# A change to a kernel

A Trainium2 kernel in raw Bass. Each change is traced through the code before it is run; then its result is given, and at the end why.

## The inputs

From the reference program:

~~~python
D_MODEL = 2048
BATCH = 1
SEQ = 256
DEPTH = 2
GRID_W = 64
CTX_LEN = 256
ROPE_THETA = 10000.0
Q_BLOCK = 128
LN_EPS = 1e-6
RMS_EPS = 1e-6
A_HEADS = 8
A_Q_LORA = 768
A_KV_LORA = 512
A_NOPE = 128
A_ROPE = 64
A_V = 128
A_SCALE = (A_NOPE + A_ROPE) ** -0.5
B_HEADS = 8
B_KV_HEADS = 2
B_GROUP = B_HEADS // B_KV_HEADS
B_HEAD_DIM = 128
B_SCALE = B_HEAD_DIM ** -0.5
A_WIDTH = A_HEADS * A_V
B_WIDTH = B_HEADS * B_HEAD_DIM
ATTN_WIDTH = A_WIDTH + B_WIDTH
ATTN_IN = A_Q_LORA + A_KV_LORA + A_ROPE + B_WIDTH + 2 * B_KV_HEADS * B_HEAD_DIM + ATTN_WIDTH
C_EXPAND = 2
C_WIDTH = C_EXPAND * D_MODEL
C_GROUPS = 16
C_GROUP_DIM = C_WIDTH // C_GROUPS
N_EVEN = (DEPTH + 1) // 2
N_ODD = DEPTH // 2
DEEPNORM_ALPHA = (2.0 * DEPTH) ** 0.25
DEEPNORM_BETA = (8.0 * DEPTH) ** -0.25
DEPTH_2 = 1
MIX_WIDTH = D_MODEL
HEAD_DIM = 128
DELTA_WIDTH = MIX_WIDTH // 2
N_DELTA_HEADS = DELTA_WIDTH // HEAD_DIM
DILATED_WIDTH = MIX_WIDTH - DELTA_WIDTH
N_BRANCH = 3
ATTN_BLOCK = 128
def setup_inputs(seed=0):
    out = dict(first_inputs(seed))
    for name, value in second_inputs(seed + 1).items():
        if name != "x":
            out[name + "_2"] = value
    return out
def setup_inputs(seed=0):
    import zlib
    import numpy as np
    out = dict(_drawn_inputs(seed))
    spreads = {}
    factors = {'ctx': 8.0,
     'c_ctx': 4.612,
     'ada_b': 8.0,
     'w_in_attn': 2.682,
     'wq_b': 8.0,
     'q_lora_norm': 8.0,
     'kv_lora_norm': 8.0,
     'wkv_b': 3.773,
     'q_norm_b': 8.0,
     'k_norm_b': 8.0,
     'norm_mix_w_2': 3.936,
     'delta_norm_w_2': 6.729,
     'norm_ffn_w_2': 11.956,
     'norm_final_w_2': 7.927}
    for name, (base, spread) in spreads.items():
        noise = np.random.default_rng([zlib.crc32(name.encode()), seed]).standard_normal(out[name].shape)
        drawn = base * np.exp(spread * noise) if base else spread * noise
        out[name] = __import__('jax').numpy.asarray(drawn.astype(out[name].dtype))
    for name, factor in factors.items():
        out[name] = (out[name] * factor).astype(out[name].dtype)
    return out
~~~

## The kernel

This version passes the check below. Parts that the changes do not touch are left out, as marked.

~~~python
from contextlib import ExitStack
import itertools
import math
import numpy as np
import concourse.bass as bass
from concourse import mybir
F32 = mybir.dt.float32
F32R = mybir.dt.float32r
I32 = mybir.dt.int32
ALU = mybir.AluOpType
ACT = mybir.ActivationFunctionType
AX = mybir.AxisListType
D = 2048
KT = 16
# ... lines 15 to 20 left out
SLAB = 53132
# ... lines 22 to 41 left out
    cols, at, n = {}, [], 0
# ... lines 43 to 49 left out
    return cols, np.ascontiguousarray(np.concatenate(at, axis=1))
def constants():
# ... lines 52 to 65 left out
    first = [("cosA", np.tile(ca, (2, 1))), ("sinA", sign * np.tile(sa, (2, 1))), ("cosB", cb), ("sinB", sign * sb)]
# ... lines 67 to 74 left out
    up = (p[:, None] <= p[None, :]).astype(np.float32)
# ... lines 76 to 87 left out
    return {"base": blocks(base), "first": blocks(first), "fft": blocks(fft), "dil": blocks(dil), "delta": blocks(delta)}
# ... lines 89 to 94 left out
class Linear:
    def __init__(self, name, w, kts, segs, outs, split, rows=0, roll=0, apart=None):
# ... lines 97 to 103 left out
        for i, (m, cols) in enumerate(outs):
# ... lines 105 to 109 left out
        self.us = []
MIXER = [("qkv", 2), ("qkv", 3), ("z", 0), ("z", 1), ("qkv", 0), ("qkv", 1), ("qkv", 4), ("qkv", 5)]
# ... lines 112 to 120 left out
def plan():
# ... lines 122 to 125 left out
    for b in range(8):
        add(("ada", b), ("ada_w", 0), KT, [(512 * b, 512)], [(128, 512)], split=False)
    w = ("w_in_attn", 0)
    add("cq", w, KT, [(0, 768)], full * 6)
    add("qb0", w, KT, [(1344, 512)], full * 4)
    add("ckv", w, KT, [(768, 512)], full * 8)
# ... lines 132 to 142 left out
    for half in range(2):
        for b in range(4):
            add(("fg", half, b), w, KT, [(4096 + 2048 * half + 512 * b, 512)], full * 4, apart="columns")
# ... lines 146 to 152 left out
            add(("d" + x, hf), w, KT, [(base + 1024 * br + 256 * hf, 256) for br in range(3)], full * 6)
    add("ab", w, KT, [(4096, 32)], [(32, T)])
    for name, b in MIXER:
        add((name, b), w, KT, [((3072 if name == "z" else 0) + 512 * b, 512)], full * 4)
    for b in range(4):
        add(("oM", b), ("w_out_2", 0), KT, [(512 * b, 512)], full * 4, roll=8)
    for half in range(2):
        for b in range(11 * half, 11 * half + 11):
            add(("ff", b), ("w_ffn_in_2", 0), KT, [(256 * b, 256), (5632 + 256 * b, 256)], full * 4)
# ... lines 162 to 173 stand in the diff
        if L.name == PAIR[0]:
            order += [(name, n) for n in range(L.n) for name in PAIR]
        elif L.name in (ATT_FIRST[0][0], OUT_FIRST[0][0]):
            order += ATT_FIRST if L.name == ATT_FIRST[0][0] else OUT_FIRST
        elif L.name not in begun and L.name not in (PAIR[1], ATT_FIRST[2][0], OUT_FIRST[2][0]):
            order += [(L.name, n) for n in range(L.n)]
    units = []
    for name, n in order:
        L = lin[name]
        L.us.append(len(units))
        assert len(L.us) == n + 1
        units.append((L, L.cuts[n], L.cuts[n + 1]))
    assert all(len(L.us) == L.n for L in ls)
    return lin, units, head
LIN, UNITS, HEAD = plan()
# ... lines 189 to 192 left out
def pack_units(inputs):
    out = np.empty(OFFSETS[-1], np.float32)
    for u, (L, k0, k1) in enumerate(UNITS):
# ... lines 196 to 201 left out
        if L.apart == "columns":
# ... lines 203 to 205 left out
def pack_later(inputs):
    w = np.asarray(inputs["ada_w"])
    out = np.empty((len(LATER), 8, 128, 1024), np.float32)
    for n, (layer, blk) in enumerate(LATER):
# ... lines 210 to 215 left out
def plan_later():
    steps, ends = {}, {}
    first, n = LIN["ckv"].us[0], 0
    last, fg = LIN[("oA", 2)].us[3], LIN[("fg", 0, 2)].us[0]
    credit = 0.0
    for u in range(first, len(UNITS)):
        if n == 128 or last < u < fg or (n == 96 and u < fg):
            continue
        credit += 96 / (last + 1 - first) if u < fg else 1.0
# ... lines 225 to 233 left out
    assert n == 128 and min(u for u, ns in steps.items() if 96 in ns) >= fg
    return steps, ends
LATER_STEPS, LATER_ENDS = plan_later()
RAW_OF = [u % 6 if u < len(HEAD) - 4 else (u + 2) % SLOTS for u in range(len(UNITS))]
SPLIT = list(itertools.accumulate((L.split for L, _, _ in UNITS), initial=0))
HIGH_OF = [(SPLIT[u] % (4 if u < len(HEAD) - 4 else HIGH)) if UNITS[u][0].split else None for u in range(len(UNITS))]
def before(of):
    last, out = {}, []
    for u, b in enumerate(of):
        out.append(last.get(b) if b is not None else None)
# ... lines 244 to 259 stand in the diff
    def restart(self):
        self.held = {}
    def up(self, sem, *names, by=1):
        self.held[sem] = self.held.get(sem, 0) + by
        for n in names:
            self.value[n] = (sem, self.held[sem])
        return self.handle(sem), by
    def now(self, sem):
        return self.handle(sem), self.held.get(sem, 0)
class Banks:
# ... lines 270 to 274 left out
    def claim(self, ring, name):
        i = self.turn.get(ring, 0)
        self.turn[ring] = i + 1
        b = ring[i % len(ring)]
        before = self.holds.get(b)
        self.holds[b] = name
        self.where[name] = b
        return b, before
# ... lines 283 to 288 stand in the diff
TAIL = (0, 1, 2, 3)
class Blank:
    def then_inc(self, sem, n):
        return self
    def wait_ge(self, sem, n):
        return self
    def dma_start(self, *a, **k):
        return self
# ... lines 297 to 330 left out
def under(first, rates, second):
    for n in rates:
        run_on(first, n)
        run_on(second)
        yield
def program(nc, a, out, cmaps):
    with ExitStack() as ctx:
        made = {}
        def sem(name):
            if name not in made:
                made[name] = ctx.enter_context(nc.semaphore(name))
            return made[name]
        base = -(-nc.sbuf_base // 32) * 32
        ctx.enter_context(nc.sbuf_tensor("slab", [128, SLAB], F32))
# ... lines 345 to 350 left out
        psum = [ctx.enter_context(nc.psum_tensor(f"bank{i}", [128, 512], F32)) for i in range(8)]
        tally, banks = Tally(sem), Banks()
        counting = [True]
        up, now = tally.up, tally.now
        def at(*name):
            if counting[0]:
                return None, 0
            s, v = tally.value[name]
            return sem(s), v
        def ps(*name):
            return psum[banks.where[name]]
        def claim(e, ring, *name):
            b, before = banks.claim(ring, name)
            if before is not None:
                e.wait_ge(*at("out", *before))
            return psum[b]
# ... lines 367 to 374 left out
        class Region:
# ... lines 376 to 385 left out
            def const(self, name):
                cols, width = cmaps[name]
                v = self.take(width)
                named = {k: v[:, c:c + n] for k, (c, n) in cols.items()}
# ... lines 390 to 410 left out
        end, K.at = K.at, acc_at
# ... lines 412 to 429 left out
        xt, ct = R.take(2, D), R.take(2, D)
        R.at = (R.size - UNIT) // 8 * 8
        raw.append((piece(R.base + R.at, UNIT, F32), piece(R.base + R.at, UNIT, F32R)))
        own = R.take(2, 2, 512)
        R.at = mark
        gate, gate_r = R.place(KT, T)
        (cq, cqr), (ckv, ckvr), kpe = R.place(6, T), R.place(4, 512), R.take(512)
# ... lines 437 to 442 left out
        qb, kb, vb = R.take(8, T), R.take(2, 512), R.take(4, T)
# ... lines 444 to 461 left out
        R.at = norm_at
        n1 = norm_place()
        R.at = 0
# ... lines 465 to 479 left out
        R.at = after_H
# ... lines 481 to 487 left out
        mark1, R.at = R.at, mix_at
        Pt, rt = [R.take(4, T)], [R.take(512)]
        assert R.at <= mix_at + 8 * T
        R.at = mark1
# ... lines 492 to 497 left out
        R.at = mark0
# ... lines 499 to 527 left out
        R.at = after_H
# ... lines 529 to 551 left out
        def first_unit(name):
            return LIN[name].us[0]
        att = [(h, qt) for h in list(range(8, 16)) + list(range(8)) for qt in range(2)]
        NATT = len(att)
        def sync_program(e):
            for u, (L, k0, k1) in enumerate(UNITS):
# ... lines 558 to 560 left out
                e.dma_start(unit_view(raw[RAW_OF[u]][0], u), src).then_inc(*up(f"w_slot{RAW_OF[u]}", ("landed", u), by=16))
            for b in (3, 0, 1, 2):
                e.wait_ge(*at("stored row", b))
                e.dma_start(out[0, 0:128, b * 512:(b + 1) * 512], osb[b]).then_inc(*up("out_dma", ("out stored", 0), by=16))
# ... lines 565 to 567 left out
        def pe_unit(e, name, n, held, operands, ready=None):
            L = LIN[name]
            u, k0, k1 = L.us[n], L.cuts[n], L.cuts[n + 1]
            e.wait_ge(*at("lo", u) if L.split else at("landed", u))
            sets = [(q, x) for q, members in enumerate(L.groups) for x in range(len(members))]
            steps = [(kt, q, x) for kt in range(k0, k1) for q, x in sets]
            by_output = n == L.n - 1 and name in ENDS
            if by_output:
                for kt in range(k0, k1):
                    for step in (ready(kt) if ready is not None else []):
                        e.wait_ge(*at(*step))
                steps = [(kt, q, x) for q, x in sets for kt in range(k0, k1)]
            for kt, q, x in steps:
                i, m, off, cols = L.groups[q][x]
                if not by_output and q + x == 0:
                    for step in (ready(kt) if ready is not None else []):
                        e.wait_ge(*at(*step))
                if kt == 0 and x == 0:
                    held[q] = claim(e, LINS, "lin", name, q)
                o = held[q][0:m, off:off + cols]
                first, last = kt == 0 and x == 0, kt == L.kts - 1
                if L.split:
                    hi = unit_cut(high[HIGH_OF[u]][1], u)[:, kt - k0, :]
                    lo = unit_cut(raw[RAW_OF[u]][1], u)[:, kt - k0, :]
                    mm(e, o, *operands(kt, i, hi, 0), first, False)
                    mm(e, o, *operands(kt, i, hi, 1), False, False)
                    ins = mm(e, o, *operands(kt, i, lo, 0), False, last)
                else:
                    w = unit_cut(raw[RAW_OF[u]][0], u)[:, kt - k0, :]
                    ins = mm(e, o, *operands(kt, i, w), first, last)
                names = [("ps", "lin", name, q)] if last and x == len(L.groups[q]) - 1 else []
                if (kt, q, x) == steps[-1]:
                    names.append(("used", u))
                if names:
                    ins.then_inc(*up("pe_linear", *names))
            for blk in LATER_ENDS.get(u, []):
                pe_later_end(e, blk, u)
        def pe_linear(e, name, operands, ready=None, side=None, rate=1):
            held = {}
            for n in range(LIN[name].n):
                pe_unit(e, name, n, held, operands, ready)
                run_on(side, rate[n] if isinstance(rate, list) else rate)
        def pe_pair(e, names, operands, ready):
            held = ({}, {})
            for n in range(LIN[names[0]].n):
                for x, name in enumerate(names):
                    pe_unit(e, name, n, held[x], operands, ready)
        def pe_later_end(e, n, u):
            o = claim(e, SIDE if u < LIN[("oA", 0)].us[0] else SIDE[0:2], "later", n)
            e.wait_ge(*at("later summed", 8 * n + 7))
            turn_four(e, o, lambda j: acc[n % 2][:, j * 128:(j + 1) * 128], "pe_ada", ("ps", "later", n))
        def turn_four(e, o, src, sem_name, *names):
            for j in range(4):
                ins = e.transpose(o[:, j * 128:(j + 1) * 128], src(j), ident)
            return ins.then_inc(*up(sem_name, *names))
        srcs = [ct[:, 0, :], ct[:, 1, :], xt[:, 0, :], xt[:, 1, :]]
        def pe_turn_x(e, tt, g0):
# ... lines 625 to 631 stand in the diff
            w = unit_cut(raw[RAW_OF[u]][0], u)
            if n == 0:
                held[blk] = claim(e, SIDE, "ada", blk)
            e.wait_ge(*at("landed", u))
            for kt in range(4):
                ins = mm(e, held[blk][32 * kt:32 * kt + 32, :], c32[:, 4 * n + kt, :], w[:, kt, :], n == 0, n == 3)
            ins.then_inc(*up("pe_linear", ("used", u), *([("ps", "ada", blk)] if n == 3 else [])))
        def pe_ada_turn(e, blk):
            o = claim(e, SIDE, "adaT", blk)
            e.wait_ge(*at("const base"))
            e.wait_ge(*at("out", "ada", blk))
            for i in range(4):
                ins = mm(e, o[:, 2 * i:2 * i + 2], mrow[:, i * 128:(i + 1) * 128], C["twice"], i == 0, True)
# ... lines 645 to 662 stand in the diff
                if i % 2 == 0:
                    yield
                e.wait_ge(*at("rms sq", name, i))
                mm(e, o[:, 0:n], ones, tmpA[i % 2][:, 0:n], i == 0, i == tiles - 1).then_inc(
                    *up("pe_norm", ("rms mm", name, i), ("ps", "rms", name)))
        def pe_norms_first(e):
            yield from pe_rms_cols(e, "cq", 6, T)
            yield
            yield
            yield from pe_rms_cols(e, "ckv", 4, 512)
            yield
            yield
        def pe_head_rstd(e, name, tiles, tmps):
            o = claim(e, SIDE, "hrs", name)
# ... lines 677 to 682 left out
        def pe_apply(e, name, slot, p, hs):
            e.wait_ge(*at("hrs", name))
            o = claim(e, SIDE, "apply", name, p)
            for x, h in enumerate(hs):
                ins = mm(e, o[:, x * T:(x + 1) * T], spread[0:40, h * 128:(h + 1) * 128], hrr[0:40, slot, :], x == 0, True)
            ins.then_inc(*up("pe_norm", ("ps", "apply", name, p)))
        def pe_qk(e):
            yield from pe_head_rstd(e, "qb", 8, tmpA)
            yield
            yield
            for p in range(5):
                if p < 4:
                    pe_apply(e, "qb", 0, p, (2 * p, 2 * p + 1))
# ... lines 696 to 704 left out
        def pe_attention(e):
            for i in range(NATT + 4):
                if i < NATT:
                    h, qt = att[i]
                    qq = slice(qt * 128, (qt + 1) * 128)
                    if h >= 8:
                        e.wait_ge(*at("roped", ("qb", (h - 8) // 2)))
                        e.wait_ge(*at("roped", ("kb", (h - 8) // 4)))
                        o = claim(e, SIDE, "sc", i)
                        ins = mm(e, o[:, :], qb[:, h - 8, qq], kb[:, (h - 8) // 4, :], True, True)
                    else:
# ... lines 716 to 718 left out
                        o = claim(e, SIDE, "sc", i)
# ... lines 720 to 724 left out
                if 0 <= j < NATT:
                    o = claim(e, SIDE, "tp", j)
# ... lines 727 to 730 left out
                if 0 <= j < NATT and j % 2 == 1:
                    h = att[j][0]
                    o = claim(e, SIDE, "tv", h)
# ... lines 734 to 744 left out
        def pe_norm_totals(e, name, Z):
            o = claim(e, SIDE[0:2], "totals", name)
            e.wait_ge(*at("factors", name))
            mm(e, o[:, 0:8], ones, Z["red"], True, True).then_inc(*up("pe_norm", ("ps", "totals", name)))
        def pe_sums(e, name, b, tmps, Z):
            for q in (2 * b, 2 * b + 1):
                if q == 0:
                    claim(e, (7,), "sums", name)
# ... lines 753 to 755 left out
                for j in range(2):
                    i = 2 * q + j
                    for t in range(2):
                        first, last = i + t == 0, i == KT - 1
                        e.wait_ge(*at(name, "in", i))
                        mm(e, o[:, 8 * t:8 * t + 4], X[:, i, t * 128:(t + 1) * 128], Z["cx"][:, i, :], first, last)
                        ins = mm(e, o[:, 8 * t + 4:8 * t + 6], tmps[q % 2][:, j * T + t * 128:j * T + (t + 1) * 128], Z["cq"][:, i, :],
# ... lines 763 to 765 left out
        def pe_square_sums(e, name, b, tmps):
            for q in (5,) if b == 2 else (6, 7):
                if q == 5:
                    claim(e, (7,), "sums", name)
# ... lines 770 to 779 left out
        def pe_rows(e, name, which, n, Z):
            o = claim(e, SIDE[0:2], "rows", name, which)
# ... lines 782 to 786 left out
        def pe_result(e, b):
            for tt in range(2):
                o = claim(e, SIDE[0:2], "fT", tt, b)
# ... lines 790 to 792 left out
        def plain(kt, i, w, y):
            return w[:, i * 128:(i + 1) * 128], HLT[y][:, kt, :]
        def both(kt, i, w, y):
# ... lines 796 to 1061 left out
        def pe_out_first(e, operands):
            held = {("oM", 0): {}, ("oM", 1): {}}
# ... lines 1064 to 1072 left out
        def tensor_program(e):
# ... lines 1074 to 1079 left out
            pe_linear(e, "kb", both, side=side, rate=2)
            attention = pe_attention(e)
            pe_linear(e, ("gate", 2), plain, side=side, rate=2)
            pe_linear(e, ("gate", 3), plain, side=side, rate=2)
            run_on(side, 99)
            pe_linear(e, ("gate", 0), plain, side=attention, rate=2)
            pe_linear(e, ("gate", 1), plain, side=attention, rate=2)
# ... lines 1087 to 1099 left out
            held = {("oA", 0): {}, ("oA", 1): {}}
            side = itertools.chain(pe_sums(e, "n1", 0, tmpA, n1), pe_sums(e, "n1", 1, tmpA, n1))
            for x, (name, n) in enumerate(ATT_FIRST):
                pe_unit(e, name, n, held[name], of_y, lambda kt: [("y split", (kt + 8) % 16 // 2)] if name[1] == 0 and kt % 2 == 0 else [])
# ... lines 1104 to 1174 left out
        def act_hi(e, upto):
            for u in range(ahead_act[0], min(upto + 1, len(UNITS))):
                if UNITS[u][0].split:
                    e.wait_ge(*at("landed", u))
                    if HIGH_BEFORE[u] is not None:
                        e.wait_ge(*at("used", HIGH_BEFORE[u]))
                    e.copy(unit_view(high[HIGH_OF[u]][1], u), unit_view(raw[RAW_OF[u]][0], u)).then_inc(*up("w_hi", ("hi", u)))
            ahead_act[0] = max(ahead_act[0], upto + 1)
        def act_pair(e, names):
            for n in range(LIN[names[0]].n):
                for name in names:
                    act_hi(e, LIN[name].us[n] + 2)
        def act_units(e, name, side=None, rate=1, upto=len(UNITS)):
            L = LIN[name]
            for n in range(L.n):
                if L.split:
                    act_hi(e, min(L.us[n] + 2, upto))
                run_on(side, rate[n] if isinstance(rate, list) else rate)
        def act_out(e, name, q, dst, src, *names):
            e.wait_ge(*at("ps", "lin", name, q))
            return e.copy(dst, src(ps("lin", name, q))).then_inc(*up("act_out", ("out", "lin", name, q), *names))
        whole = lambda b: b[:, :]
        pair = lambda b: two(b[:, :])
        def act_const(e, name, view):
            e.dma_start(view["all"], a["const_" + name]).then_inc(*up("const_" + name, ("const " + name,), by=16))
        def act_head(e):
            e.dma_start(col, a["columns"]).then_inc(*up("columns", ("columns",), by=16))
            for t in range(2):
                e.dma_start(xt[:, t, :], a["x"][0, t * 128:(t + 1) * 128, :]).then_inc(*up(f"x_in{t}", ("x landed", 2 + t), by=16))
            act_const(e, "base", C)
            e.wait_ge(*at("columns"))
            e.activation(cv[:, :, 0], V("c", 0, 16), ACT.Silu).then_inc(*up("act_head", ("cv0",)))
            e.activation(cv[:, :, 1], V("c_ctx", 0, 16), ACT.Silu).then_inc(*up("act_head", ("cv",)))
# ... lines 1208 to 1222 stand in the diff
            e.wait_ge(*at("ps", "ada", blk))
            e.copy(mrow, ps("ada", blk)[:, :]).then_inc(*up("act_head", ("out", "ada", blk)))
        def act_more_loads(e):
            act_const(e, "first", fc)
            for n, d in enumerate(("fwd", "bwd")):
                e.dma_start(alg[:, 8 * n:8 * n + 8], a[f"a_log_{d}_2"][0, :].partition_broadcast(128)).then_inc(
# ... lines 1229 to 1258 stand in the diff
            e.activation(rs[:, tt, :], mv[:, tt, 1:2], ACT.Sqrt, bias=eps).then_inc(*up("act_head", ("deviation", tt)))
        def act_normalise(e, tt):
            e.wait_ge(*at("scale", tt))
            e.activation(srcs[tt], srcs[tt], ACT.Identity, bias=nb[:, tt, :], scale=rs[:, tt, :]).then_inc(*up("act_head", ("normed", tt)))
        def act_turned(e, tt, g):
            e.wait_ge(*at("ps", "xh", tt, g))
            e.copy((HC, HL)[tt // 2][:, 4 * g:4 * g + 4, (tt % 2) * 128:(tt % 2 + 1) * 128], v4(ps("xh", tt, g)[:, :])).then_inc(
                *up("act_head", ("out", "xh", tt, g)))
        def act_h(e, q):
            e.wait_ge(*at("mod", 0, q))
            e.wait_ge(*at("mod", 0, 4 + q))
            e.wait_ge(*at("out", "xh", 3, 3))
            for x in range(4 * q, 4 * q + 4):
                v = HL[:, x, :]
                e.activation(v, v, ACT.Identity, bias=mod[0][:, x, 0:1], scale=mod[0][:, 16 + x, 0:1]).then_inc(*up("act_h"))
            e.wait_ge(*now("act_h"))
            e.copy(HLhi[:, 4 * q:4 * q + 4, :], HL[:, 4 * q:4 * q + 4, :]).then_inc(*up("act_h", ("h hi", q)))
        def act_hc(e, q):
            e.wait_ge(*at("ctx modulated", q))
            e.copy(HChi[:, 4 * q:4 * q + 4, :], HC[:, 4 * q:4 * q + 4, :]).then_inc(*up("act_h", ("hc hi", q)))
        def act_squares(e, kind, name, tiles, tmps, n):
            for i, v in enumerate(tiles):
# ... lines 1281 to 1285 left out
        def act_rms_cols(e, name, tiles, n, count):
            yield from act_squares(e, "rms", name, tiles, tmpA, n)
            e.wait_ge(*at("ps", "rms", name))
            if name == "ckv":
                e.wait_ge(*at("rms", "cq", 5))
# ... lines 1291 to 1294 left out
        def act_norms_first(e):
            e.wait_ge(*at("out", "lin", "cq", 2))
            yield from act_rms_cols(e, "cq", [cq[:, i, :] for i in range(6)], T, 768)
            e.wait_ge(*at("out", "lin", "ckv", 3))
            yield from act_rms_cols(e, "ckv", [ckv[:, i, :] for i in range(4)], 512, 512)
# ... lines 1300 to 1306 left out
        def act_qk(e):
            e.wait_ge(*at("out", "lin", "qb1", 1))
            yield from act_head_rstd(e, "qb", [qb[:, i, :] for i in range(8)], tmpA, 1.0 / 128)
# ... lines 1310 to 1312 left out
            e.wait_ge(*at("hrs", "qb"))
# ... lines 1314 to 1317 left out
        def act_attention(e):
            for i in range(NATT + 4):
                if i < NATT:
                    scale = A_SCALE if att[i][0] < 8 else B_SCALE
                    if i == 0:
                        e.wait_ge(*at("used", LIN["kb"].us[1]))
# ... lines 1324 to 1350 left out
        def act_squares_added(e, name, b):
            for q in (2 * b, 2 * b + 1):
# ... lines 1353 to 1356 left out
                elif q == 0 and name == "n4":
                    e.wait_ge(*at("n3", "sqmm", 5))
                elif name == "n4":
# ... lines 1360 to 1364 left out
        def act_weighed(e, b):
            act_weigh(e, b, range(4 * b, 4 * b + 4))
            yield
            for tt in range(2):
                e.wait_ge(*at("ps", "fT", tt, b))
                e.copy(osb[4 * tt + b], ps("fT", tt, b)[:, :]).then_inc(*up("act_norm", ("out", "fT", tt, b)))
# ... lines 1371 to 1462 left out
        def act_gates(e):
            e.wait_ge(*at("gates landed"))
# ... lines 1465 to 1551 left out
        def act_delta(e, conv):
            e.wait_ge(*at("used", LIN[MIXER[-1]].us[3]))
# ... lines 1554 to 1577 left out
            first = first_unit(("oM", 0))
# ... lines 1579 to 1596 left out
        def act_ffn(e, b):
# ... lines 1598 to 1605 left out
            if half == 1 and b == 11:
                e.wait_ge(*at("used", LIN[("oX", 0, 3)].us[5]))
            e.copy(acthi[:, i:i + 2, :], act[:, i:i + 2, :]).then_inc(*up("act_ffn", ("act hi", b)))
            yield
        def scalar_program(e):
# ... lines 1611 to 1623 left out
            for x, (v, o, n) in enumerate(((cq, cqhi, 5), (ckv, ckvhi, 3))):
                e.wait_ge(*at("rms", ("cq", "ckv")[x], n))
# ... lines 1626 to 1631 left out
            def gate_out(b):
                for q in range(2):
                    i = 4 * b + 2 * q
                    e.wait_ge(*at("ps", "lin", ("gate", b), q))
                    e.activation(gate[:, i:i + 2, :], pair(ps("lin", ("gate", b), q)), ACT.Silu).then_inc(
# ... lines 1637 to 1659 left out
            e.wait_ge(*at("used", LIN[("wkv", 3)].us[0]))
            e.dma_start(X[:, :, :], a["x_turned"].rearrange("p (a b) -> p a b", a=KT)).then_inc(*up("x_turned", ("x turned",), by=16))
# ... lines 1662 to 1671 left out
            e.dma_start(pos_i, a["positions_2"][0, :].partition_broadcast(32)).then_inc(*up("positions", ("positions",), by=16))
# ... lines 1673 to 1683 left out
            for half in range(2):
                for b in range(4):
# ... lines 1686 to 1689 left out
                    for q in range(2):
                        i = 4 * b + 2 * q
                        if half == 1 and b + q == 0:
                            e.wait_ge(*at("used", LIN[("oF", 0, 3)].us[3]))
                        e.wait_ge(*at("ps", "lin", ("fg", half, b), q))
                        e.activation(fy[:, i:i + 2, :], pair(ps("lin", ("fg", half, b), q)), ACT.Silu).then_inc(
# ... lines 1696 to 1734 left out
            for name, b in MIXER:
                act_units(e, (name, b), side, upto=first_unit(("oM", 0)) - 1)
                for q in range(2):
                    if name == "z":
                        i = 4 * b + 2 * q
                        e.wait_ge(*at("ps", "lin", ("z", b), q))
                        e.activation(z[:, i:i + 2, :], pair(ps("lin", ("z", b), q)), ACT.Silu).then_inc(
                            *up("act_out", ("out", "lin", ("z", b), q)))
# ... lines 1743 to 1748 left out
                    for x in range(2):
                        t = 4 * b + 2 * q + x
                        e.mul(qkv[:, t, :], ps("lin", ("qkv", b), q)[:, x * T:x * T + T], V("conv", 48 + t)).then_inc(*up("act_out"))
                    act_out(e, ("qkv", b), q, cstage[:, n % 4, :], whole)
# ... lines 1753 to 1755 left out
            for name, n in OUT_FIRST:
                act_hi(e, LIN[name].us[n] + 2)
# ... lines 1758 to 1769 left out
            for half in range(2):
                for b in range(11 * half, 11 * half + 11):
                    act_units(e, ("ff", b), side)
                    for q in range(2):
# ... lines 1774 to 1776 left out
                        act_out(e, ("ff", b), q, cst[n % 4][:, :], whole)
# ... lines 1778 to 1793 left out
            for b in (3, 0, 1, 2):
                e.wait_ge(*at("stored row", 4 + b))
                e.dma_start(out[0, 128:256, b * 512:(b + 1) * 512], osb[4 + b]).then_inc(*up("out_dma_act", ("out stored", 1), by=16))
            e.wait_ge(*at("out stored", 1))
        def dve_lo(e, upto):
            for u in range(ahead_dve[0], min(upto + 1, len(UNITS))):
                if UNITS[u][0].split:
                    e.wait_ge(*at("hi", u))
                    e.tensor_tensor(unit_view(raw[RAW_OF[u]][1], u), unit_view(raw[RAW_OF[u]][0], u),
                                    unit_view(high[HIGH_OF[u]][1], u).bitcast(F32), ALU.subtract).then_inc(*up("w_lo", ("lo", u)))
            ahead_dve[0] = max(ahead_dve[0], upto + 1)
        def dve_after(e, u, part=None):
            for n in LATER_STEPS.get(u, [])[0 if part != 1 else 1:1 if part == 0 else None]:
                dve_later(e, n)
            for blk in LATER_ENDS.get(u, []) if part != 1 else []:
                dve_later_end(e, blk)
        def dve_pair(e, names):
            for n in range(LIN[names[0]].n):
                for name in names:
                    dve_lo(e, LIN[name].us[n] + 2)
                    dve_after(e, LIN[name].us[n])
        def dve_units(e, name, side=None, rate=1, upto=len(UNITS)):
            L = LIN[name]
            for n in range(L.n):
                if L.split:
                    dve_lo(e, min(L.us[n] + 2, upto))
                dve_after(e, L.us[n], 0)
                run_on(side, rate[n] if isinstance(rate, list) else rate)
                dve_after(e, L.us[n], 1)
        def dve_later(e, n):
            o = acc[(n // 8) % 2]
            e.wait_ge(*at("own landed", n))
# ... lines 1826 to 1834 left out
        def dve_mod_end(e, layer, blk, n, src, *names):
            bias = V("ada_b", 48 * layer + 4 * blk, 4).unsqueeze(2).to_broadcast([128, 4, n])
            m = mod[layer][:, 4 * blk:4 * blk + 4, 0:n]
            e.tensor_tensor(m, src[:, 0:4 * n].rearrange("p (m n) -> p m n", n=n), bias, ALU.add).then_inc(
                *up("dve_mod", ("mod", layer, blk), *names))
            if 4 <= blk < 8:
                e.wait_ge(*now("dve_mod"))
                e.tensor_scalar(m, m, 1.0, None, ALU.add).then_inc(*up("dve_mod", ("mod", layer, blk)))
# ... lines 1843 to 1849 left out
        def dve_moments(e, tt):
            e.wait_ge(*at("x landed", tt))
            for g in range(4):
                e.bn_stats(st[:, tt, g, :], srcs[tt][:, g * 512:(g + 1) * 512]).then_inc(*up("dve_head"))
            e.wait_ge(*now("dve_head"))
            e.bn_aggr(mv[:, tt, :], st[:, tt, :, :]).then_inc(*up("dve_head", ("moments", tt)))
        def dve_scale(e, tt):
            e.wait_ge(*at("deviation", tt))
            e.reciprocal(rs[:, tt, :], rs[:, tt, :]).then_inc(*up("dve_head"))
# ... lines 1859 to 1887 stand in the diff
            e.tensor_tensor(HLr[:, v, :], HL[:, v, :], HLhi[:, v, :].bitcast(F32), ALU.subtract).then_inc(*up("dve_h", ("h", q)))
        def dve_hc_modulate(e, q):
            e.wait_ge(*at("out", "xh", 1, 3))
            e.wait_ge(*now("dve_mod"))
            for x in range(4 * q, 4 * q + 4):
                v = HC[:, x, :]
                e.tensor_scalar(v, v, mod[0][:, 16 + x, 1:2], mod[0][:, x, 1:2], ALU.mult, ALU.add).then_inc(
                    *up("dve_h", ("ctx modulated", q)))
        def dve_hc(e, q):
            e.wait_ge(*at("hc hi", q))
            v = slice(4 * q, 4 * q + 4)
            e.tensor_tensor(HCr[:, v, :], HC[:, v, :], HChi[:, v, :].bitcast(F32), ALU.subtract).then_inc(*up("dve_h", ("hc", q)))
        def dve_rms_cols(e, name, tiles, n, gain):
# ... lines 1901 to 1906 left out
            for i, v in enumerate(tiles):
                e.scalar_tensor_tensor(v, v, V(gain, i), sqA[:, 0:n], ALU.mult, ALU.mult).then_inc(*up("dve_norm", ("rms", name, i)))
            yield
        def dve_norms_first(e):
            yield from dve_rms_cols(e, "cq", [cq[:, i, :] for i in range(6)], T, "q_lora")
            yield from dve_rms_cols(e, "ckv", [ckv[:, i, :] for i in range(4)], 512, "kv_lora")
# ... lines 1913 to 1924 left out
        def dve_rope(e, name, n, v, cos, sin, source):
# ... lines 1926 to 1929 left out
            e.wait_ge(*at("const first"))
# ... lines 1931 to 1938 left out
        def dve_qk(e):
# ... lines 1940 to 1943 left out
            for x, (v, o, h) in enumerate(((cq, cqr, cqhi), (ckv, ckvr, ckvhi))):
# ... lines 1945 to 1948 left out
            dve_head_rstd(e, "qb", 0)
            yield
            yield
            for p in range(5):
                if p < 4:
                    dve_apply(e, "qb", p, qb[:, 2 * p:2 * p + 2, :], V("qn"))
                if p > 0:
                    dve_rope(e, ("qb", p - 1), 512, qb[:, 2 * p - 2:2 * p, :].rearrange("p a b -> p (a b)"), fc["cosB"], fc["sinB"],
                             ("applied", "qb", p - 1))
# ... lines 1958 to 2001 left out
        def dve_out(e, name, layer, col0, into):
            L = LIN[name]
# ... lines 2004 to 2052 left out
        def dve_norm(e, name, Z, h, layer):
            both, sc = name == "n1", Z["sc"]
# ... lines 2055 to 2185 left out
        def dve_folded(e, blk):
            for i in range(2):
                e.wait_ge(*at("out", "lin", ("fu", blk), i))
            for tt, op in ((0, ALU.add), (1, ALU.subtract)):
                e.tensor_tensor(uf[:, tt, :], ub[:, 0, :], ub[:, 1, :], op).then_inc(*up("dve_dft"))
# ... lines 2191 to 2266 left out
        def dve_gates(e):
            bc = lambda v: v.unsqueeze(1).to_broadcast([128, 2, 16])
            e.wait_ge(*at("gates landed"))
# ... lines 2270 to 2360 left out
        def dve_turned_back(e):
            e.wait_ge(*at("solved"))
            e.wait_ge(*at("used", LIN[MIXER[-1]].us[3]))
# ... lines 2364 to 2404 left out
        def dve_rhs(e, dr, n):
            c, hf = GRP[dr][n]
            e.wait_ge(*at("ps", "kS", dr, n))
            for j in range(4):
# ... lines 2409 to 2411 left out
                by = nbe[:, c, h:h + 1] if dr else necum[:, 0, c, h:h + 1]
                e.scalar_tensor_tensor(dst, ps("kS", dr, n)[:, js], by, old, ALU.mult, ALU.add).then_inc(
                    *up("dve_delta", *([("out", "kS", dr, n), ("rhs", dr, n)] if j == 3 else [])))
        def dve_delta(e, conv):
# ... lines 2416 to 2450 left out
            first = first_unit(("oM", 0))
# ... lines 2452 to 2470 left out
        def dve_ffn(e, b):
# ... lines 2472 to 2481 left out
            if b == 11:
                e.wait_ge(*at("used", LIN[("oX", 0, 3)].us[5]))
# ... lines 2484 to 2595 left out
        def gpsimd_program(e):
            e.memset(X[:, 14:16, :], 0.0).then_inc(*up("pool_head", ("c zero",)))
            for n in range(128):
                if n > 1:
                    e.wait_ge(*at("later summed", n - 2))
                else:
                    e.wait_ge(*at("used", max(u for u in range(len(HEAD) - 4) if RAW_OF[u] == 5)))
# ... lines 2603 to 2621 left out
            us = LIN[MIXER[-1]].us
            e.wait_ge(*at("used", us[2]))
            e.memset(VV[:, 0:24, :], 0.0).then_inc(*up("pool_delta", ("zero",)))
            e.wait_ge(*at("used", us[3]))
# ... lines 2626 to 2680 left out
~~~

## The check

Each version is built for the chip and then run in the instruction-level simulator with its race detector on. The run must end, and the outputs must be finite and agree with the reference within bounds. A version can fail by a data race, a semaphore race, a deadlock, NaN or inf, wrong values, a read of memory that it has not written, or a refusal by the build. The simulator fills memory that was never written with NaN and refuses most reads of bytes that still belong to an earlier tile.

## Change 1, to the kernel above

~~~diff
--- before.py
+++ after.py
@@ -162,12 +162,12 @@
         for b in range(4):
             add(("oX", half, b), ("w_ffn_out_2", 0), 22, [(512 * b, 512)], full * 4, rows=2816 * half)
     lin = {L.name: L for L in ls}
-    head = []
-    for q in range(4):
-        head += [(("ada", b), n) for b in (q, 4 + q) for n in range(4)]
-        for p in ((), (0,), (1,), (2, 3))[q]:
-            head += [("cq", 2 * p), ("cq", 2 * p + 1), ("qb0", p)]
-    head += [("ckv", n) for n in range(4)]
+    first, second, third = ([(("ada", b), n) for n in range(4)] for b in (0, 4, 1))
+    head = first + second + third[:2] + [("cq", 0), third[2], ("cq", 1), third[3]]
+    head += [(("ada", 5), 0), ("qb0", 0)] + [(("ada", 5), n) for n in (1, 2, 3)] + [(("ada", 2), n) for n in range(4)]
+    head += [("cq", 2), (("ada", 6), 0), ("cq", 3)] + [(("ada", 6), n) for n in (1, 2, 3)] + [("qb0", 1)]
+    head += [(("ada", 3), n) for n in range(4)] + [(("ada", 7), 0), ("cq", 4), (("ada", 7), 1), (("ada", 7), 2), ("cq", 5)]
+    head += [(("ada", 7), 3), ("qb0", 2), ("cq", 6), ("cq", 7), ("qb0", 3)] + [("ckv", n) for n in range(4)]
     begun = {name for name, _ in head}
     order = list(head)
     for L in ls:
@@ -244,16 +244,7 @@
         last[b] = u
     return out
 RAW_BEFORE, HIGH_BEFORE = before(RAW_OF), before(HIGH_OF)
-MOMENT_SLOT = {2: 2, 3: 3, 6: 0, 7: 1}
-NORM_SLOT = {5: 2, 6: 3, 10: 0, 11: 1}
-TURN_SLOT = {6: (2, 0), 7: (2, 2), 8: (3, 0), 9: (3, 2), 12: (0, 0), 13: (0, 2), 14: (1, 0), 15: (1, 2)}
-COPY_SLOT = {s + 1: name[1] for s, (name, n) in enumerate(HEAD) if name[0] == "ada" and n == 3}
-ADA_SLOT = {s + (blk != 7): blk for s, blk in COPY_SLOT.items()}
 LAST_BLOCK = dict(zip((4, 1, 5, 2, 6, 3, 7), (0, 4, 1, 5, 2, 6, 3)))
-H_SLOT = {12: 0, 18: 1, 29: 2, 39: 3}
-CTX_SLOT = {20: 0, 23: 1, 32: 2, 40: 3}
-def ahead(s):
-    return 1 if s < 38 else 3 if s < 44 else 2
 class Tally:
     def __init__(self, handle):
         self.handle, self.held, self.value = handle, {}, {}
@@ -283,6 +274,7 @@
 GROUPS = [(0, 1), (1, 1)] + [(i, 2) for i in range(2, 16, 2)]
 NORM_AHEAD = {"n1": (("fg", 0, 0), [3, 5, 6, 8]), "n2": (("dq", 0), [2, 4, 6, 8]), "n3": (("ff", 0), [2, 5])}
 LINS = (0, 1, 2, 3, 4)
+CTXB = (1, 2)
 SIDE = (5, 6, 7)
 ALLB = (0, 1, 2, 3, 4, 5, 6, 7)
 OUTB = (4, 5, 6, 7)
@@ -625,7 +617,7 @@
             e.wait_ge(*at("const base"))
             e.wait_ge(*at("normed", tt))
             for g in (g0, g0 + 1):
-                o = claim(e, LINS, "xh", tt, g)
+                o = claim(e, LINS if tt > 1 else CTXB, "xh", tt, g)
                 turn_four(e, o, lambda j: srcs[tt][:, (4 * g + j) * 128:(4 * g + j + 1) * 128], "pe_head", ("ps", "xh", tt, g))
         def pe_ada_unit(e, blk, n, held):
             u = LIN[("ada", blk)].us[n]
@@ -645,18 +637,63 @@
             ins.then_inc(*up("pe_ada", ("ps", "adaT", blk)))
         def pe_head(e):
             held = {"cq": {}, "qb0": {}, "ckv": {}}
+            def ada(b, *ns):
+                for n in ns:
+                    pe_ada_unit(e, b, n, held)
+            def by_h(name, n):
+                pe_unit(e, name, n, held[name], plain, lambda kt: [("h", kt // 4)])
             e.wait_ge(*at("cv laid"))
-            for s, (name, n) in enumerate(HEAD):
-                if name[0] == "ada":
-                    pe_ada_unit(e, name[1], n, held)
-                elif name == "ckv":
-                    pe_unit(e, name, n, held[name], both, lambda kt: [("hc", kt // 4)] if kt % 4 == 0 else [])
-                else:
-                    pe_unit(e, name, n, held[name], plain, lambda kt: [("h", kt // 4)])
-                if s in TURN_SLOT:
-                    pe_turn_x(e, *TURN_SLOT[s])
-                if s in ADA_SLOT:
-                    pe_ada_turn(e, ADA_SLOT[s])
+            ada(0, 0, 1, 2, 3)
+            pe_turn_x(e, 2, 0)
+            ada(4, 0)
+            pe_turn_x(e, 2, 2)
+            ada(4, 1)
+            pe_ada_turn(e, 0)
+            pe_turn_x(e, 3, 0)
+            ada(4, 2)
+            pe_turn_x(e, 3, 2)
+            ada(4, 3)
+            ada(1, 0)
+            pe_ada_turn(e, 4)
+            ada(1, 1, 2)
+            by_h("cq", 0)
+            ada(1, 3)
+            by_h("cq", 1)
+            pe_turn_x(e, 0, 0)
+            ada(5, 0)
+            pe_ada_turn(e, 1)
+            pe_turn_x(e, 0, 2)
+            ada(5, 1)
+            pe_turn_x(e, 1, 0)
+            pe_turn_x(e, 1, 2)
+            by_h("qb0", 0)
+            ada(5, 2, 3)
+            ada(2, 0)
+            pe_ada_turn(e, 5)
+            ada(2, 1, 2, 3)
+            ada(6, 0)
+            pe_ada_turn(e, 2)
+            by_h("cq", 2)
+            ada(6, 1)
+            by_h("cq", 3)
+            ada(6, 2, 3)
+            ada(3, 0)
+            pe_ada_turn(e, 6)
+            by_h("qb0", 1)
+            ada(3, 1, 2, 3)
+            ada(7, 0)
+            pe_ada_turn(e, 3)
+            ada(7, 1)
+            by_h("cq", 4)
+            ada(7, 2, 3)
+            pe_ada_turn(e, 7)
+            by_h("cq", 5)
+            by_h("qb0", 2)
+            by_h("cq", 6)
+            by_h("cq", 7)
+            by_h("qb0", 3)
+            for n in range(4):
+                pe_unit(e, "ckv", n, held["ckv"], both, lambda kt: [("hc", kt // 4)] if kt % 4 == 0 else [])
         def pe_rms_cols(e, name, tiles, n):
             o = claim(e, SIDE, "rms", name)
             for i in range(tiles):
@@ -1208,15 +1245,56 @@
             e.wait_ge(*now("act_head"))
             e.wait_ge(*at("c zero"))
             e.copy(c32[:, :, 0:2], cv).then_inc(*up("act_head", ("cv laid",)))
-            for s, (name, n) in enumerate(HEAD):
-                late = s >= 38
-                if s in COPY_SLOT:
-                    act_ada_copy(e, COPY_SLOT[s])
-                if not late:
-                    act_hi(e, s + ahead(s))
-                act_head_side(e, s)
-                if late:
-                    act_hi(e, s + ahead(s))
+            act_deviation(e, 2)
+            act_normalise(e, 2)
+            for t in range(2):
+                e.dma_start(ct[:, t, :], a["ctx"][0, t * 128:(t + 1) * 128, :]).then_inc(*up(f"ctx_in{t}", ("x landed", t), by=16))
+            act_deviation(e, 3)
+            act_normalise(e, 3)
+            act_ada_copy(e, 0)
+            for tt in (2, 3):
+                for g in range(4):
+                    act_turned(e, tt, g)
+            act_ada_copy(e, 4)
+            act_h(e, 0)
+            act_hi(e, LIN["cq"].us[0])
+            act_deviation(e, 0)
+            act_normalise(e, 0)
+            act_hi(e, LIN["cq"].us[1])
+            act_ada_copy(e, 1)
+            act_deviation(e, 1)
+            act_normalise(e, 1)
+            act_turned(e, 0, 0)
+            act_turned(e, 0, 1)
+            act_hi(e, LIN["qb0"].us[0])
+            for tt, g in ((0, 2), (0, 3), (1, 0), (1, 1), (1, 2), (1, 3)):
+                act_turned(e, tt, g)
+            act_ada_copy(e, 5)
+            act_hc(e, 0)
+            act_h(e, 1)
+            act_ada_copy(e, 2)
+            act_hi(e, LIN["cq"].us[3])
+            act_ada_copy(e, 6)
+            act_hi(e, LIN["qb0"].us[1])
+            act_hc(e, 1)
+            act_h(e, 2)
+            act_ada_copy(e, 3)
+            act_hi(e, LIN["cq"].us[4])
+            act_hc(e, 2)
+            act_hi(e, LIN["cq"].us[5])
+            act_ada_copy(e, 7)
+            act_hi(e, LIN["qb0"].us[2])
+            act_h(e, 3)
+            act_hi(e, LIN["qb0"].us[3])
+            act_hc(e, 3)
+            act_hi(e, LIN["ckv"].us[0])
+            act_more_loads(e)
+            for q in range(3):
+                act_out(e, "cq", q, cq[:, 2 * q:2 * q + 2, :], pair)
+            for q in range(2):
+                act_out(e, "qb0", q, qb[:, 2 * q:2 * q + 2, :], pair)
+            for u in LIN["ckv"].us:
+                act_hi(e, u + 2)
         def act_ada_copy(e, blk):
             if blk in LAST_BLOCK:
                 e.wait_ge(*at("ps", "adaT", LAST_BLOCK[blk]))
@@ -1229,30 +1307,6 @@
                     *up("gates_in", ("gates landed",), by=16))
                 e.dma_start(dtb[:, 8 * n:8 * n + 8], a[f"dt_bias_{d}_2"][0, :].partition_broadcast(128)).then_inc(
                     *up("gates_in", ("gates landed",), by=16))
-        def act_head_side(e, s):
-            if s == 2:
-                for t in range(2):
-                    e.dma_start(ct[:, t, :], a["ctx"][0, t * 128:(t + 1) * 128, :]).then_inc(*up(f"ctx_in{t}", ("x landed", t), by=16))
-            if s == 36:
-                act_more_loads(e)
-            if s - 1 in TURN_SLOT:
-                tt, g0 = TURN_SLOT[s - 1]
-                for g in (g0, g0 + 1):
-                    act_turned(e, tt, g)
-            if s in NORM_SLOT:
-                act_normalise(e, NORM_SLOT[s])
-            if s - 1 in MOMENT_SLOT:
-                act_deviation(e, MOMENT_SLOT[s - 1])
-            if s == LIN["ckv"].us[0] - 1:
-                for q in range(3):
-                    act_out(e, "cq", q, cq[:, 2 * q:2 * q + 2, :], pair)
-            if s == LIN["ckv"].us[0]:
-                for q in range(2):
-                    act_out(e, "qb0", q, qb[:, 2 * q:2 * q + 2, :], pair)
-            if s in H_SLOT:
-                act_h(e, H_SLOT[s])
-            if s - 1 in CTX_SLOT:
-                act_hc(e, CTX_SLOT[s - 1])
         def act_deviation(e, tt):
             e.wait_ge(*at("moments", tt))
             e.wait_ge(*at("const base"))
@@ -1859,29 +1913,54 @@
             e.wait_ge(*now("dve_head"))
             e.scalar_tensor_tensor(nb[:, tt, :], mv[:, tt, 0:1], -1.0, rs[:, tt, :], ALU.mult, ALU.mult).then_inc(
                 *up("dve_head", ("scale", tt)))
+        def dve_ada_end(e, blk):
+            e.wait_ge(*at("columns"))
+            e.wait_ge(*at("ps", "adaT", blk))
+            dve_mod_end(e, 0, blk, 2, ps("adaT", blk), ("out", "adaT", blk))
         def dve_head(e):
-            for s, (name, n) in enumerate(HEAD):
-                late = s >= 38
-                if not late:
-                    dve_lo(e, s + ahead(s))
-                if s in MOMENT_SLOT:
-                    dve_moments(e, MOMENT_SLOT[s])
-                if s - 2 in MOMENT_SLOT:
-                    dve_scale(e, MOMENT_SLOT[s - 2])
-                if s in ADA_SLOT:
-                    blk = ADA_SLOT[s]
-                    e.wait_ge(*at("columns"))
-                    e.wait_ge(*at("ps", "adaT", blk))
-                    dve_mod_end(e, 0, blk, 2, ps("adaT", blk), ("out", "adaT", blk))
-                if s - 1 in H_SLOT:
-                    dve_h(e, H_SLOT[s - 1])
-                if s in CTX_SLOT:
-                    dve_hc_modulate(e, CTX_SLOT[s])
-                if s - 2 in CTX_SLOT:
-                    dve_hc(e, CTX_SLOT[s - 2])
-                if late:
-                    dve_lo(e, s + ahead(s))
-                dve_after(e, s)
+            dve_moments(e, 2)
+            dve_moments(e, 3)
+            dve_scale(e, 2)
+            dve_scale(e, 3)
+            dve_ada_end(e, 0)
+            dve_moments(e, 0)
+            dve_scale(e, 0)
+            dve_ada_end(e, 4)
+            dve_h(e, 0)
+            dve_lo(e, LIN["cq"].us[0])
+            dve_moments(e, 1)
+            dve_scale(e, 1)
+            dve_lo(e, LIN["cq"].us[1])
+            dve_ada_end(e, 1)
+            dve_lo(e, LIN["qb0"].us[0])
+            dve_hc_modulate(e, 0)
+            dve_ada_end(e, 5)
+            dve_hc(e, 0)
+            dve_h(e, 1)
+            dve_lo(e, LIN["cq"].us[2])
+            dve_ada_end(e, 2)
+            dve_lo(e, LIN["cq"].us[3])
+            dve_hc_modulate(e, 1)
+            dve_ada_end(e, 6)
+            dve_lo(e, LIN["qb0"].us[1])
+            dve_hc(e, 1)
+            dve_h(e, 2)
+            dve_hc_modulate(e, 2)
+            dve_ada_end(e, 3)
+            dve_lo(e, LIN["cq"].us[4])
+            dve_hc(e, 2)
+            dve_lo(e, LIN["cq"].us[5])
+            dve_ada_end(e, 7)
+            dve_lo(e, LIN["qb0"].us[2])
+            dve_h(e, 3)
+            dve_lo(e, LIN["cq"].us[7])
+            dve_hc_modulate(e, 3)
+            dve_lo(e, LIN["qb0"].us[3])
+            dve_hc(e, 3)
+            dve_lo(e, LIN["ckv"].us[0])
+            for u in LIN["ckv"].us:
+                dve_lo(e, u + 2)
+                dve_after(e, u)
         def dve_h(e, q):
             e.wait_ge(*at("h hi", q))
             v = slice(4 * q, 4 * q + 4)
~~~

### Trace

1. The diff, in order.
 - `head` in `plan()` is rewritten by hand. It fixes the unit numbers, and through them `RAW_OF`, `HIGH_OF` and every "landed"/"used" wait.
 - The tables `MOMENT_SLOT` to `CTX_SLOT` and the function `ahead` go; `LAST_BLOCK` stays.
 - `CTXB = (1, 2)` is new: a ring of PSUM banks 1 and 2, used in `pe_turn_x` for tt 0 and 1.
 - `pe_head` becomes a written-out sequence (semaphores `pe_linear`, `pe_head`, `pe_ada`).
 - The tail of `act_head` becomes a written-out sequence (`act_head`, `act_h`, `w_hi`), and `act_head_side` goes.
 - `dve_head` becomes a written-out sequence (`dve_head`, `dve_mod`, `dve_h`, `w_lo`), and `dve_ada_end` is new.

2. Unit numbers. `first` is ada0 at 0-3, `second` ada4 at 4-7, `third[:2]` ada1 at 8, 9. Then cq0=10, ada1.2=11, cq1=12, ada1.3=13, ada5.0=14, qb0.0=15, ada5.1-3=16-18, ada2=19-22, cq2=23, ada6.0=24, cq3=25, ada6.1-3=26-28, qb0.1=29, ada3=30-33, ada7.0=34, cq4=35, ada7.1=36, ada7.2=37, cq5=38, ada7.3=39, qb0.2=40, cq6=41, cq7=42, qb0.3=43, ckv=44-47. That makes 32+8+4+4 = 48 units, and each name appears with n rising, so `assert len(L.us) == n + 1` holds.

3. Raw slots. Can the PE's slightly different order starve the loads? Unit u below 44 uses slot u%6 and follows unit u-6. The PE takes 11 before 10, 13 before 12, 16 before 15, 24 before 23, 26 before 25, 30 before 29, and 36 before 35. Loading 16 needs unit 10 used, and the PE has used 10 before it asks for 16. Loading 36 needs 30 used, which comes well before. The largest displacement is one unit against a depth of six, so this closes. The wait lines of `sync_program` themselves are left out; `RAW_BEFORE` is the only printed rule.

4. High slots. The split units below 44 in order are 10, 12, 15, 23, 25, 29, 35, 38, 40, 41, 42, 43, taking slots 0,1,2,3,0,1,2,3,0,1,2,3. `act_hi` waits on `("used", HIGH_BEFORE[u])`: unit 25 waits for 10, unit 40 for 25, unit 43 for 38. The PE uses all of those earlier, so the order is closed by that wait.

5. Banks. Does `CTXB` lose track of a bank also in `LINS`? `claim` looks up `self.holds.get(b)` by bank, not by ring, so the previous holder is found whichever ring took it. The x turns take 0,1,2,3,4,0,1,2 from `LINS`. cq then claims three groups: its q is 0, 1, 2, since `act_out` copies three, and the ring index runs 8, 9, 10, giving banks 3, 4, 0. The context turns alternate 1, 2, and qb0 takes ring indices 11, 12, banks 1 and 2, after the last context turns. Each claim waits on `at("out", ...)` of the holder, and `act_turned` supplies those for (0,0)...(1,3). The open cq banks 3, 4, 0 are not touched by `CTXB`. This closes for memory.

6. Now the three in-order streams against one another, at the head. Pairs of waits are followed by value. ACT: after `("cv laid",)` it runs `act_deviation(2)`, `act_normalise(2)`, the ctx DMAs, `act_deviation(3)`, `act_normalise(3)`, `act_ada_copy(0)`, eight `act_turned`, `act_ada_copy(4)`, `act_h(0)`, `act_hi(10)`, `act_deviation(0)`.
 DVE: `dve_moments(2)`, `dve_moments(3)`, `dve_scale(2)`, `dve_scale(3)`, `dve_ada_end(0)`, `dve_moments(0)`, `dve_scale(0)`, `dve_ada_end(4)`, `dve_h(0)`.
 DVE's first two scales need `("deviation", 2)` and `("deviation", 3)`, and ACT's normalises need `("scale", 2)` and `("scale", 3)`. ACT's deviation 3 comes after normalise 2, and DVE's scale 2 comes before scale 3, so these meet.

7. Suspicion: does `dve_scale(0)` come before something ACT needs to reach `act_deviation(0)`? `dve_scale` begins `e.wait_ge(*at("deviation", tt))`. The only producer is the activation in `act_deviation`, `.then_inc(*up("act_head", ("deviation", tt)))`. Counting `act_head`: cv0=1, cv=2, cv laid=3, deviation 2=4, normed 2=5, deviation 3=6, normed 3=7, copy of ada 0=8, eight turned copies to 16, copy of ada 4=17, deviation 0=18. So `dve_scale(0)` waits for act_head >= 18.

8. Before that eighteenth increment ACT must pass `act_h(0)`. It has `e.wait_ge(*at("mod", 0, q))` and `e.wait_ge(*at("mod", 0, 4 + q))`, with q = 0: blocks 0 and 4. `dve_mod_end` for block 0 increments `dve_mod` to 1. For block 4 it increments to 2 and, as `4 <= blk < 8`, again to 3, which rebinds `("mod", 0, 4)` to 3. `act_h(0)` therefore waits for dve_mod >= 3. The only writer is `dve_ada_end(e, 4)`, which DVE issues after `dve_scale(0)`.

9. Could another line break the ring? The two loads of ct are issued by ACT before `act_h`, so `dve_moments(0)` completes and DVE reaches `dve_scale(0)` with dve_mod at 1. The PE can finish ada4 and `pe_ada_turn(e, 4)`, since copy 4 (act_head 17) is issued before `act_h(0)`; so "ps adaT 4" is available, but DVE is not at that read. No other engine increments `act_head` or `dve_mod` in the printed head. ACT and DVE each follow their own program in order; the Trainium skill gives both queues as strict FIFO and says engines meet only through semaphores. Neither can pass its wait: ACT holds at dve_mod 1 < 3, DVE at act_head 17 < 18.

10. The removed schedule for comparison: by `MOMENT_SLOT` and `ADA_SLOT`, scale and the ada ends were interleaved by slot s on DVE, with `H_SLOT` 12 after `dve_scale` of tt 0 at s=8, and `act_deviation(0)` at s=7. The new order puts the context's deviation after `act_h(0)` on ACT but keeps its scale before block 4's end on DVE.

11. Remaining places, briefly. `dve_lo(12)` comes after `dve_scale(1)`, which waits for `act_deviation(1)`; ACT puts that after `act_ada_copy(1)`, which needs the PE's ada1.3. The PE reaches that after cq0, which needs only `dve_lo(10)` and `dve_h(0)`, so this pair closes. The later stages are never reached.

12. Forecast: the ring of step 9 is met on every schedule, early in the head, before any wrong bytes can be read. ACT stops in `act_h(0)` and DVE in `dve_scale(0)`, and the PE then starves at cq0's "lo" wait. No race found above comes before it. The version should hang or be found as a deadlock.

Verdict before the run: it deadlocks (chance of passing: 3 in 100).

### Result

The version deadlocked.

~~~text
DeadlockException: Deadlock detected!
simulate(): machine quiescent with 7 timeline(s) still parked — deadlock:
  Core 0: DVE waits for ACT, ACT waits for DVE.
  Core 0: DVE is stuck at I-26491 (Reciprocal, kernel.py:1912): act_head (Sem112) is 17 and must be >= 18. ACT I-23343 (Activation, kernel.py:1313) would add 1, but comes 8 instructions after I-23332, where ACT is stuck; 18 more instructions would add to it.
  Core 0: ACT is stuck at I-23332 (EventSemaphore, just before kernel.py:1327): dve_mod (Sem135) is 1 and must be >= 3. DVE I-26496 (TensorTensor, kernel.py:1892) would add 1, but comes 3 instructions after I-26491, where DVE is stuck; 42 more instructions would add to it.
  Core 0: PL is stuck at I-30956 (DMACopy, kernel.py:2682): pe_linear (Sem100) is 11 and must be >= 42. PE I-436 (Matmult, kernel.py:559) would add 1, but comes 36 instructions after I-397, where PE is stuck; 591 more instructions would add to it.
  Core 0: SP is stuck at I-31433 (DMACopy, kernel.py:553): pe_linear (Sem100) is 11 and must be >= 12. PE I-436 (Matmult, kernel.py:559) would add 1, but comes 36 instructions after I-397, where PE is stuck; 591 more instructions would add to it.
  Core 0: PE is stuck at I-397 (EventSemaphore, just before kernel.py:559): w_lo (Sem137) is 0 and must be >= 1. DVE I-26502 (TensorTensor, kernel.py:1856) would add 1, but comes 6 instructions after I-26491, where DVE is stuck; 446 more instructions would add to it.
~~~

## Trying a fix

Steps 7 to 9 found this ring: DVE's Reciprocal in `dve_scale(e, 0)` has act_head at 17 of 18, while ACT's wait in `act_h(e, 0)` has dve_mod at 1 of 3. Scale 0 must follow block 4's end, as deviation 0 follows `act_h(e, 0)`.

~~~diff
--- before.py
+++ after.py
@@ -1925,8 +1925,8 @@
             dve_ada_end(e, 0)
             dve_moments(e, 0)
-            dve_scale(e, 0)
             dve_ada_end(e, 4)
             dve_h(e, 0)
             dve_lo(e, LIN["cq"].us[0])
+            dve_scale(e, 0)
             dve_moments(e, 1)
             dve_scale(e, 1)
~~~

`dve_ada_end(e, 4)` now lifts dve_mod to 3, ACT passes `act_h(e, 0)` and `act_hi` of unit 10, then reaches deviation 0. Followed onward, the hand-written streams meet through unit 43, with the high slots and banks closed. The remaining risk is a hidden fault in the left-out load waits or in memory shared with later units. Chance of passing: 84 in 100.

The patched version passed the check.

The pass confirms that the ring is gone and that no second deadlock lay behind it in the simulator; the patched version was not run on a chip. The patch cures the fault and gives up no part of the change. "Scale 0 must follow block 4's end" holds only with ACT's order kept: `act_deviation(e, 0)` ahead of `act_h(e, 0)` would also break the ring, by the printed lines. That alternative was not run.

## Why change 1 failed

The rule comes from the code: each engine's program is issued in order, and `e.wait_ge` blocks what follows it on that engine. Two engines therefore stop when each has its wait ahead of the increment that the other needs.

Before the change, DVE also ran scale 0 (s=8) ahead of block 4's end (s=9). ACT's deviation at s=7, ahead of `act_h` at s=12, protected it.

A chip would hang too: the waits cannot be met, which the Trainium skill's page on debugging hangs names as a cause. Not run there.

The trace in hindsight. Steps 7 and 8 decided it, and step 9 closed the ring. The 11 in `pe_linear` (eight units of blocks 0 and 4, three of block 1) confirms step 12's PE stop at cq0's "lo" wait.

Step 3's list ends "and 36 before 35" and misses one: `ada(7, 2, 3)` takes unit 39 before cq5, unit 38. Its bound of one unit still holds.

Step 11, "needs only `dve_lo(10)` and `dve_h(0)`", is incomplete as a list of waits: cq0 also claims banks 3, 4 and 0 and so waits for the copies of xh (2,3), (3,0) and (3,1). ACT issues those before `act_h(e, 0)`, for whose "h hi" increment `dve_h(e, 0)` waits, so they add no further condition and the step's conclusion stands.

Step 3 rested on left-out loading lines, and step 5 inferred cq's three groups from `act_out`. The failing run stopped too early to settle steps 3 to 5 and 11. The patched version ran to the end with the same head order, slots and rings, which bears out their conclusions that these places close, though not each reason given.

To carry over. When slot tables are replaced by hand-written sequences per engine, number each semaphore's increments and check that the waits close no cycle: a wait may stand ahead of an increment that another engine needs, unless the increment it waits for is itself held, directly or through further engines, behind a wait for that increment. Here moving `act_deviation(e, 0)` behind `act_h(e, 0)` required moving `dve_scale(e, 0)` behind `dve_ada_end(e, 4)`.
